# A change to a kernel

A Trainium2 kernel in Tile. Each change is traced through the code before it is run; then its result is given, and at the end why.

## The inputs

From the reference program:

~~~python
D_MODEL = 1024
BATCH = 1
SEQ = 256
DEPTH = 2
GRID_W = 64
CTX_LEN = 256
F32 = jnp.float32
N_EVEN = (DEPTH + 1) // 2
N_ODD = DEPTH // 2
A_HEADS = 4
A_DK = 128
A_DV = 128
A_WIDTH = A_HEADS * A_DK
A_CHUNK = 64
A_IN = 5 * A_WIDTH
B_HEADS = 8
B_KV_HEADS = 2
B_HEAD_DIM = 64
B_QW = B_HEADS * B_HEAD_DIM
B_KVW = B_KV_HEADS * B_HEAD_DIM
B_IN = B_QW + 2 * B_KVW
B_WINDOW = 128
B_BLOCK = 128
ROPE_BASE = 10000.0
EVEN_IN = A_IN + B_IN
EVEN_OUT = A_HEADS * A_DV + B_QW
C_GROUP = 16
C_GROUPS = 32
C_WIDTH = C_GROUP * C_GROUPS
C_STATE = 64
R_HEADS = 8
R_HEAD = 64
R_WIDTH = R_HEADS * R_HEAD
R_LORA_W = 64
R_LORA_A = 64
R_LORA_G = 128
R_SPLITS = (R_WIDTH, R_WIDTH, R_WIDTH, R_LORA_W, R_LORA_W, R_LORA_A, R_LORA_A, R_LORA_G)
R_IN = sum(R_SPLITS)
ODD_IN = C_WIDTH + R_IN
ODD_OUT = C_WIDTH + R_WIDTH
D_FF = 2816
N_EXPERTS = 8
TOP_K = 2
E_FF = 2816
DEEPNORM_ALPHA = (2 * DEPTH) ** 0.25
DEEPNORM_BETA = (8 * DEPTH) ** -0.25
LN_EPS = 1e-5
RWKV_GN_EPS = 64e-5
~~~

The reference program's inputs, by name, type and shape:

~~~text
x: float32 [1, 256, 1024]
c: float32 [1, 1024]
ctx: float32 [1, 256, 1024]
c_ctx: float32 [1024]
ada_w: float32 [2, 1024, 6144]
ada_b: float32 [2, 6144]
ln_g: float32 [2, 2, 1024]
ln_b: float32 [2, 2, 1024]
ev_w_in: float32 [1, 1024, 3328]
ev_w_out: float32 [1, 1024, 1024]
hg_lb: float32 [1, 512]
hg_norm_g: float32 [1, 512]
attn_sink: float32 [1, 8]
ffn_w_gate: float32 [1, 1024, 2816]
ffn_w_up: float32 [1, 1024, 2816]
ffn_w_down: float32 [1, 2816, 1024]
od_w_in: float32 [1, 1024, 2432]
od_w_out: float32 [1, 1024, 1024]
s5_lam_re: float32 [1, 2, 32, 64]
s5_lam_im: float32 [1, 2, 32, 64]
s5_log_dt: float32 [1, 2, 32]
s5_b_re: float32 [1, 32, 64, 16]
s5_b_im: float32 [1, 32, 64, 16]
s5_c_re: float32 [1, 32, 16, 64]
s5_c_im: float32 [1, 32, 16, 64]
s5_d: float32 [1, 512]
s5_glu_w: float32 [1, 512, 512]
rwkv_mu: float32 [1, 1920]
rwkv_w0: float32 [1, 2, 512]
rwkv_w2: float32 [1, 2, 64, 512]
rwkv_a0: float32 [1, 2, 512]
rwkv_a2: float32 [1, 2, 64, 512]
rwkv_g2: float32 [1, 128, 512]
rwkv_k_k: float32 [1, 512]
rwkv_k_a: float32 [1, 512]
rwkv_r_k: float32 [1, 8, 64]
rwkv_ln_g: float32 [1, 512]
rwkv_ln_b: float32 [1, 512]
moe_router_w: float32 [1, 1024, 8]
moe_router_b: float32 [1, 8]
moe_w_gate: float32 [1, 8, 1024, 2816]
moe_w_up: float32 [1, 8, 1024, 2816]
moe_w_down: float32 [1, 8, 2816, 1024]
~~~

## The kernel

This version passes the check below. Parts that the changes do not touch are left out, as marked.

~~~python
from contextlib import ExitStack
import numpy as np
import concourse.bass as bass
import concourse.tile as tile
from concourse import mybir
F32 = mybir.dt.float32
F32R = mybir.dt.float32r
I32 = mybir.dt.int32
U32 = mybir.dt.uint32
AF = mybir.ActivationFunctionType
OP = mybir.AluOpType
AX = mybir.AxisListType
PSUM = bass.MemoryType.PSUM
D = 1024
KB = 8
T = 512
FF = 2816
FB = 22
NE = 8
MRAW = 8
# ... lines 21 to 34 left out
def layout(inp):
# ... lines 36 to 46 left out
    for h in range(4):
        for s in (0, 512, 1024):
            order.append(np.arange(s + h * 128, s + h * 128 + 128))
        order.append(np.arange(1536 + h * 128, 1536 + h * 128 + 128))
    for h in range(4):
        order.append(np.arange(2048 + h * 128, 2048 + h * 128 + 128))
    for j in range(4):
        order.append(np.concatenate([np.arange(2560 + j * 64, 2560 + j * 64 + 64),
                                     np.arange(2560 + (4 + j) * 64, 2560 + (4 + j) * 64 + 64)]))
    order.append(np.arange(3072, 3200))
    order.append(np.arange(3200, 3328))
# ... lines 58 to 80 left out
    wg, wu = (f[n][0].reshape(NE, KB, 128, FF) for n in ("moe_w_gate", "moe_w_up"))
    wd = f["moe_w_down"][0].reshape(NE, FB, 128, D)
    up = []
    for c in range(6):
        f0, f1 = c * 512, min(c * 512 + 512, FF)
        for w in (wg, wu):
            ku = 4 if c < 5 else 8
            for k in range(0, KB, ku):
                up.append(w[:, k:k + ku, :, f0:f1].transpose(0, 2, 1, 3).reshape(NE, 128, 2048))
    dn = [wd[:, n:n + 2].transpose(0, 2, 1, 3).reshape(NE, 128, 2048) for n in range(0, FB, 2)]
    a["moe_w"] = np.stack(up + dn, 1)
    a["moe_router_w"] = f["moe_router_w"][0].reshape(KB, 128, NE).transpose(1, 0, 2)
# ... lines 93 to 101 left out
def constants():
# ... lines 103 to 110 left out
    neg[:, 0] = np.where(i[None] <= i[:, None], 0.0, -1e30)
    neg[:, 1] = np.where(i[None] >= i[:, None], 0.0, -1e30)
# ... lines 113 to 120 left out
    inv = (np.float32(10000.0) ** (-np.arange(16, dtype=np.float32) / np.float32(16))).astype(np.float32)
    ang = np.concatenate([(pos // 64).astype(np.float32)[:, None] * inv,
                          (pos % 64).astype(np.float32)[:, None] * inv], -1)
# ... lines 124 to 129 left out
    same = (i[:, None] // 64 == i[None] // 64)
# ... lines 131 to 143 left out
class Build:
# ... lines 145 to 150 left out
        if self.dumps is not None and name in self.a:
            self.nc.sync.dma_start(self.a[name], ap)
    def mm(self, out, lhsT, rhs, start, stop):
        self.nc.tensor.matmul(out, lhsT, rhs, start=start, stop=stop, skip_group_check=True)
# ... lines 155 to 157 left out
    def evac(self, out, in_):
        self.flip ^= 1
        if self.flip:
            self.nc.scalar.copy(out, in_)
        else:
            self.nc.vector.tensor_copy(out, in_)
    def split(self, pool, raw, shape, tag, bufs=None):
# ... lines 165 to 172 left out
            self.last_lo = self.nc.gpsimd.tensor_sub(lo, raw, hi.bitcast(F32)).ins
        return hi, lo
    def rstd(self, pool, var, n, eps, op=OP.add):
        V = self.nc.vector
        t = pool.tile([128, 4, n], F32, name="nwt", tag=f"nwt{n}", bufs=2)
        v, y, w, s = (t[:, i] for i in range(4))
# ... lines 179 to 187 stand in the diff
        raw = self.wraw.tile([128, kb, 128] if kb else [128, 2, 512], F32, name="wraw", tag="wraw")
        self.nc.sync.dma_start(raw, src)
        return raw
    def split_w(self, raw, shape):
        self.wsp.append(self.wsp.pop(0))
        return self.split(self.wsp[-1], raw, shape, "w")
    def gemm(self, out, raw, xh, xl, order=None):
# ... lines 195 to 197 left out
        for n, k in enumerate(order):
# ... lines 199 to 202 left out
    def rows(self, out, raws, act, tiles, first=True, last=True):
        for j, (n, raw) in enumerate(raws):
# ... lines 205 to 211 left out
    def gate_rows(self, pool, m, c, streams=(0, 1), bank=None):
        g = pool.tile([128, len(streams), D], F32, name="gb", tag="gb", bufs=1)
        for i, s in enumerate(streams):
# ... lines 215 to 221 left out
    def add_rows(self, pool, t, h, p, g, alpha=None, bufs=2):
        V = self.nc.vector
        hs = slice(h * 512, h * 512 + 512)
        x, z = self.x[t // 2][:, t % 2, hs], pool.tile([128, 512], F32, name="z", tag="z", bufs=bufs)
        V.tensor_mul(z, p, g[:, hs])
        if alpha is None:
            return V.tensor_add(x, x, z)
        V.scalar_tensor_tensor(x, x, alpha, z, op0=OP.mult, op1=OP.add)
    BANKS = dict(A=2, B=1, C=2, D=3)
# ... lines 231 to 234 left out
    def bank(self, use, name=None):
# ... lines 236 to 238 left out
        return self.ps.tile([128, 512], F32, name=name or use, tag=kind, bufs=self.BANKS[kind])
# ... lines 240 to 243 left out
    def psum_mx(self, name=None):
        return self.bank("mx", name)
    def psum_ax(self, name=None):
        return self.bank("ax", name)
    def run(self):
        tc, nc, a = self.tc, self.nc, self.a
        with ExitStack() as es:
            self.es = es
            self.per = es.enter_context(tc.tile_pool(name="per", bufs=1))
            self.ps = es.enter_context(tc.tile_pool(name="ps", bufs=1, space=PSUM))
# ... lines 254 to 256 left out
            self.wsp = [self.wes.enter_context(tc.tile_pool(name="wsp", bufs=2))]
            self.setup()
            if self.stop == 'rwkv':
                self.open_x()
                self.phase("dense")
                with tc.tile_pool(name="adap", bufs=1) as self.adap:
                    self.ada_bufs = 2
                    for _ in self.early():
# ... lines 265 to 268 left out
                with tc.tile_pool(name="hraw", bufs=1) as hr:
                    hs = self.make_h(self.new_h(), hr, self.x, lambda k, s: m[:, 8 + k, s:s + 1], lambda k, s: m[:, k, s:s + 1])
                self.save_x()
            else:
                hs, e1 = self.layer0()
            self.xes.close()
            self.layer1(hs, e1)
# ... lines 276 to 284 left out
    def setup(self):
        nc, a, per = self.nc, self.a, self.per
# ... lines 287 to 289 left out
        nc.gpsimd.iota(jp, pattern=[[1, 128]], base=0, channel_multiplier=-1)
# ... lines 291 to 309 left out
    def ada(self, l, chunks):
        nc, a = self.nc, self.a
        for n in chunks:
# ... lines 313 to 323 left out
            self.evac(row, p)
# ... lines 325 to 334 left out
    def ada_sums(self, l, chunks, streams):
        nc, a = self.nc, self.a
        ns = len(streams)
        for n in chunks:
            acc = self.adap.tile([128, ns, 512], F32, name="adas", tag="adar" if ns == 1 else "adas", bufs=1)
            for s in range(4):
                raw = self.adap.tile([128, 2, 512], F32, name="adaw", tag="adaw", bufs=self.ada_bufs)
                nc.sync.dma_start(raw, a["ada_w"][l, n, :, s * 2:s * 2 + 2])
                for k in range(2):
                    for i, st in enumerate(streams):
                        col = self.scol[:, s * 2 + k, st:st + 1]
                        if s == 0 and k == 0:
                            nc.scalar.activation(acc[:, i], raw[:, k], AF.Copy, scale=col)
# ... lines 348 to 353 left out
            for i, st in enumerate(streams):
# ... lines 355 to 358 left out
                nc.vector.reduce_sum(t, q.rearrange("p (b k) -> p b k", k=128), axis=AX.X)
# ... lines 360 to 364 left out
    def make_h(self, hs, rawp, tiles, scale, bias, streams=(0, 1), raws=None, bank=None, blocks=range(KB)):
        nc = self.nc
        V = nc.vector
# ... lines 368 to 391 left out
    def layer0(self):
# ... lines 393 to 403 left out
        hs = self.new_h()
# ... lines 405 to 411 left out
        yp = yes.enter_context(tc.tile_pool(name="yp", bufs=1))
# ... lines 413 to 415 left out
        mp = e2.enter_context(tc.tile_pool(name="mp", bufs=4, side="right"))
# ... lines 417 to 429 left out
        def ahead():
# ... lines 431 to 443 left out
        for _ in fill:
# ... lines 445 to 448 left out
        lp = e2.enter_context(tc.tile_pool(name="lnp", bufs=1, side="right"))
# ... lines 450 to 456 left out
        self.wsp.append(e2.enter_context(tc.tile_pool(name="wsq", bufs=2, side="right")))
        fill = self.early()
        hs, norm, tail = self.norm(lp, 0, 0, m, 24)
# ... lines 460 to 490 left out
        two = [up(f, slice(256, 512)) for f in range(2)]
# ... lines 492 to 496 left out
        for n, (f0, f1) in enumerate(parts):
# ... lines 498 to 507 left out
            if n == 3:
                for _ in fill:
                    pass
                hs, norm, tail = self.norm(lp, 0, 1, self.mod[1], 0)
# ... lines 512 to 523 left out
        for _ in tail((2, 3)):
# ... lines 525 to 566 left out
    def gla_head(self, mp, h, block, ahead=None):
        nc = self.nc
        V = nc.vector
# ... lines 570 to 572 left out
        nc.scalar.activation(q, pq, AF.Tanh, scale=0.5)
        V.scalar_tensor_tensor(q, q, 1.0, pq, op0=OP.add, op1=OP.mult)
# ... lines 575 to 630 left out
        S = [{}, {}]
# ... lines 632 to 649 left out
        nc.scalar.activation(gs, p, AF.Tanh, scale=0.5)
        V.scalar_tensor_tensor(gs, gs, 1.0, p, op0=OP.add, op1=OP.mult)
        po = self.psum_mx()
        for c in range(4):
            cs = slice(c * 128, c * 128 + 128)
            todo = [(att[:, cs], v[:, c])]
# ... lines 656 to 666 left out
        rs = self.rstd(mp, ss, 4, 1e-6)
# ... lines 668 to 677 left out
    def attention(self, mp, block):
        nc = self.nc
        V = nc.vector
# ... lines 681 to 703 left out
        h2 = lambda g: slice(g * 64, g * 64 + 64)
        for qt in range(4):
# ... lines 706 to 708 left out
            for j in range(4):
                ps = [self.psum_ax() for _ in range(2)]
# ... lines 711 to 740 left out
                po = self.psum_ax()
# ... lines 742 to 759 left out
    def norm(self, lp, l, i, m, c0, raws=None, rawp=None):
        nc = self.nc
        V = nc.vector
# ... lines 763 to 769 left out
        hs = self.new_h() if raws is None else None
        def norm(s):
            xt = [self.x[s][:, t] for t in range(2)]
            st = lp.tile([128, 2, 2, 6], F32, name="bst", tag="bst", bufs=2)
            mv = lp.tile([128, 2, 2], F32, name="mv", tag="mv", bufs=2)
# ... lines 775 to 779 left out
            rs = self.rstd(lp, mv[:, :, 1], 2, 1e-5)
            nb = lp.tile([128, 2], F32, name="nb", tag="nb", bufs=2)
# ... lines 782 to 785 left out
        def tail(tiles=range(4)):
# ... lines 787 to 796 left out
    def layer1(self, hs, e1):
# ... lines 798 to 801 left out
        yp = yes.enter_context(tc.tile_pool(name="yp1", bufs=1, side="right"))
# ... lines 803 to 832 left out
        before, inv = {}, {}
# ... lines 834 to 875 left out
        for n, _ in enumerate(units):
# ... lines 877 to 883 left out
        for _ in s5:
# ... lines 885 to 897 left out
        self.lnp = em.enter_context(tc.tile_pool(name="lnp1", bufs=1))
        mp = em.enter_context(tc.tile_pool(name="moe", bufs=1))
# ... lines 900 to 908 left out
        self.mraw = em.enter_context(tc.tile_pool(name="mraw", bufs=1, side="right"))
        self.ring = [self.mraw] * MRAW + [self.mx]
        first = [n for c in range(3) for n in [*range(c * 4, c * 4 + 4)] + ([20 + c * 2, 21 + c * 2] if c else [])]
        ahead = [self.moe_load(0, n) for n in first[:MRAW]]
        kp = em.enter_context(tc.tile_pool(name="mk", bufs=1, side="right"))
# ... lines 914 to 926 left out
        V = nc.vector
# ... lines 928 to 968 left out
        for n, _ in enumerate(fill()):
# ... lines 970 to 973 left out
        for _ in ops:
# ... lines 975 to 995 left out
        V = self.nc.vector
# ... lines 997 to 1014 left out
        V = nc.vector
        one = lambda n, shape: sp.tile(shape, F32, name=n, bufs=1)
# ... lines 1017 to 1066 left out
        V.scalar_tensor_tensor(t2, t2, 1.0, r, op0=OP.add, op1=OP.mult)
        poly(t3, t1, (2.443315711809948e-5, -1.388731625493765e-3, 4.166664568298827e-2, -0.5))
        V.tensor_scalar(t3, t3, 1.0, None, op0=OP.add)
        V.tensor_scalar(t1, k, -1.5, 0.25, op0=OP.add, op1=OP.mult)
        V.tensor_scalar(t1, t1, M, None, op0=OP.add)
        V.tensor_scalar(t1, t1, M, None, op0=OP.subtract)
        V.scalar_tensor_tensor(k, t1, -4.0, k, op0=OP.mult, op1=OP.add)
        odd, t5 = x, r
        V.tensor_scalar(odd, k, 1.0, None, op0=OP.is_equal)
        V.tensor_scalar(t5, k, 3.0, None, op0=OP.is_equal)
# ... lines 1077 to 1150 left out
    def s5_ops(self, sp):
        nc, a = self.nc, self.a
        V = nc.vector
# ... lines 1154 to 1161 left out
        for e in range(8):
            to, half = self.s5_dram[e // 2], e % 2
            ps = slice(e * 2, e * 2 + 2)
# ... lines 1165 to 1207 left out
    def s5(self, sp, yp):
        nc, a, tc = self.nc, self.a, self.tc
        V = nc.vector
        m4 = lambda n, shape: sp.tile(shape, F32, name=n, tag="m4", bufs=2)
        gl = []
        for e in range(8):
# ... lines 1214 to 1228 left out
            pv = self.psum_tp().rearrange("p (a d r c) -> p a d r c", a=2, d=2, r=2)
# ... lines 1230 to 1257 left out
            todo = []
# ... lines 1259 to 1306 left out
        V = self.nc.vector
        yh, yl = (y[:, b] for y in self.s_y)
        two = lambda x: x.rearrange("p (a b) -> p a b", b=64)
# ... lines 1310 to 1312 left out
    def rwkv_in(self, e1, rA, rB, block):
        nc, a, tc = self.nc, self.a, self.tc
        V = nc.vector
        rp = e1.enter_context(tc.tile_pool(name="rin", bufs=1))
# ... lines 1317 to 1354 left out
    def rwkv_prep(self, rA, rp, prep):
        nc, a = self.nc, self.a
        V = nc.vector
        one = lambda n, shape, p=rp: p.tile(shape, F32, name=n, bufs=1)
# ... lines 1359 to 1378 left out
        def lora(d, i):
# ... lines 1380 to 1385 left out
            rows = slice(d * 64, d * 64 + 64)
            ps = []
# ... lines 1388 to 1406 left out
        def decays(i):
            out = []
            for d in range(2):
# ... lines 1410 to 1412 left out
                nc.scalar.activation(od(aa, d), ch(pa), AF.Tanh, bias=half[:, 2 + d, i:i + 1], scale=0.5)
# ... lines 1414 to 1416 left out
                nc.scalar.activation(ex, cs, AF.Exp, scale=-0.5 * CW)
                nc.scalar.activation(cs, cs, AF.Exp, scale=0.5 * CW)
                out.append((aa, ex, cs))
            return out
        def keys(i):
            kk, sq = t2("rkk"), t2("rsk", bufs=1)
            nc.scalar.activation(kk, k[:, i], AF.Copy, scale=col[:, 0, i:i + 1])
            nc.scalar.square(sq, kk)
            p = self.psum_mx()
# ... lines 1426 to 1428 left out
            p = self.psum_mx()
# ... lines 1430 to 1433 left out
        def products(i, kk, parts):
            for d, (aa, ex, en) in enumerate(parts):
                X = rp.tile([128, 8, 4, 64], F32, name="rX", tag="rX", bufs=2)
# ... lines 1437 to 1439 left out
                V.tensor_mul(X[:, :, 0], ch(t), ch(en))
                V.scalar_tensor_tensor(X[:, :, 2, 1:], kko[:, :, 1:], -0.5, ch(ex)[:, :, :63], op0=OP.mult, op1=OP.mult)
                V.tensor_scalar(X[:, :, 2, 0:1], kko[:, :, 0:1], -0.5, None, op0=OP.mult)
                pg = self.psum_mx().rearrange("p (c t) -> p c t", t=64)
                for c in range(8):
                    for h in range(2):
                        hr = slice(h * 64, h * 64 + 64)
                        self.mm(pg[hr, c], X[hr, c, 0], X[hr, c, 2], True, True)
                G = t2("rG", [128, 8, 64], 1)
                V.tensor_mul(G, pg, tri[:, 0, None, :].to_broadcast([128, 8, 64]))
                nc.sync.dma_start(self.d_g[d, :, i].rearrange("c p t -> p c t"), G)
                nc.scalar.activation(aa, aa, AF.Identity, scale=ka[:, 0, i:i + 1], bias=ka[:, 1, i:i + 1])
                V.tensor_mul(ch(aa), ch(aa), od(k[:, i], d))
                V.tensor_mul(X[:, :, 1], ch(aa), ch(en))
                nc.scalar.copy(X[:, 4:, 3], od(ex, d)[:, 4:])
                V.tensor_copy(self.r_last[:, d, :, i:i + 1], ch(ex)[:, :, 63:64])
                dx = self.d_x[d][:, :, i].rearrange("c p x -> p c x")
                nc.sync.dma_start(dx[:, :4, :192], X[:, :4, :3].rearrange("p c s t -> p c (s t)"))
                nc.sync.dma_start(dx[:, 4:], X[:, 4:].rearrange("p c s t -> p c (s t)"))
# ... lines 1459 to 1462 left out
        for i in range(4):
            if i < 3:
                parts.append(decays(i + 1))
                prep(6 + i)
                kk.append(keys(i + 1))
            products(i, kk[i], parts[i])
    def rwkv_values(self, rB):
# ... lines 1470 to 1473 left out
        for t in range(4):
# ... lines 1475 to 1477 left out
            for d, x in enumerate((vt, rev)):
                pt = self.psum_mx()
# ... lines 1480 to 1484 left out
    TILES = [[(slice(0, 128), 64, 192)], [(slice(0, 64), 0, 64), (slice(64, 128), 192, 256)]]
    PLACE = {5: (0, slice(0, 64)), 6: (0, slice(64, 128)), 4: (1, slice(0, 64)), 7: (1, slice(64, 128))}
    def rwkv_gates(self, rV, rB):
        nc, a = self.nc, self.a
        V = nc.vector
        k, r, g2, col, bd = self.r_k, self.r_r, self.r_g2, self.rcol, self.bd
# ... lines 1491 to 1497 left out
        for n, pieces in enumerate(self.TILES):
            pg, pb = self.psum_mm(), self.psum_mx()
            f, c = self.r_f[:, n], self.r_c[:, n]
            for rows, t0, t1 in pieces:
                nc.sync.dma_start(c[rows], self.d_v[0][256 + t0:256 + t1])
                self.mm(pg[rows], self.r_tg[:, t0:t1], g2, True, True)
                for i in range(4):
                    self.mm(pb[rows, i * 2:i * 2 + 2], k[:, i, 256 + t0:256 + t1], bd[:, ::64], True, True)
            b = rV.tile([128, 8], F32, name="rbt", tag="rbt", bufs=2)
            nc.scalar.copy(f, pg)
            nc.scalar.copy(b, pb[:, :8])
# ... lines 1509 to 1513 left out
    def rwkv_inverse(self, es):
        nc = self.nc
        V = nc.vector
        rp = es.enter_context(self.tc.tile_pool(name="rinv", bufs=1, side="right"))
# ... lines 1518 to 1524 left out
        W = rp.tile([128, 32, 32], F32, name="rW", tag="rW", bufs=1)
        nc.scalar.copy(W, M[:, 0:32, 32:64].rearrange("p s t -> p t s"))
        nc.gpsimd.dma_start(dw[:, 32:64], W)
        P = rp.tile([128, 512], F32, name="rP", bufs=1)
        for m in (2, 4, 8, 16):
            nb = 32 // m
            step = 2 * m * 65
            def view(s0, t0, ns, nt):
                full = Mf[:, s0 * 64 + t0:]
                ap = full[:, 0:1]
                return bass.AP(tensor=ap.tensor, offset=ap.offset, ap=[ap.ap[0], [step, nb], [64, ns], [1, nt]])
            Pv = P[:, :nb * m * m].rearrange("p (b s t) -> p b s t", s=m, t=m)
            def tmp():
                t = rp.tile([128, 512], F32, name="rt", tag="rt", bufs=3)
                return t[:, :nb * m * m].rearrange("p (b s t) -> p b s t", s=m, t=m)
            bc = lambda ap, s, u: ap.to_broadcast([128, nb, s, u])
# ... lines 1541 to 1555 left out
        W = rp.tile([128, 32, 32], F32, name="rW", tag="rW", bufs=1)
        nc.scalar.copy(W, M[:, 0:32, 0:32].rearrange("p s t -> p t s"))
        nc.scalar.dma_start(dw[:, 0:32], W)
    SEQ = [[0, 1, 2, 3, 4, 5, 6, 7], [3, 2, 1, 0, 7, 6, 5, 4]]
    def unit_tiles(self, pool, apart=False):
        lk = pool.tile([128, 2, 4, 64], F32, name="lk", tag="lk", bufs=3 if apart else 6)
        zh = pool.tile([128, 4, 128], F32, name="zh", tag="zh", bufs=3 if apart else 6)
        return lk, zh
    def unit_before(self, i, d, rp, lk, zh, zp=None):
        nc = self.nc
        V = nc.vector
        tri = self.tri
        h2 = lambda h: slice(h * 64, h * 64 + 64)
        hi = h2(1)
        p128 = lambda n: self.psum_mx(n).rearrange("p (a b) -> p a b", a=4)
        ch = self.SEQ[d][i]
        lat = ch >= 4
        X = rp.tile([128, 4, 256], F32, name="uX", tag="uX", bufs=2)
        n = 256 if lat else 192
        nc.sync.dma_start(X[:, :, :n], self.d_x[d][ch][:, :, :n])
        if i:
            for h in range(2):
                nc.sync.dma_start(lk[h2(h), h], self.d_x[d][ch][h2(h), :, 128:192])
        bc = lambda ap: ap[:, None, :].to_broadcast([ap.shape[0], 4, 64])
        z = R = None
        if lat:
            t0 = (ch - 4) * 64
            r = self.r_r[:, :, t0:t0 + 64]
            R = zp.tile([128, 4, 64], F32, name="uRr", tag="uRr", bufs=6)
# ... lines 1585 to 1594 stand in the diff
            pg = p128(f"gram{d}{i}")[:, :, :64]
            for p in range(4):
                for h in range(2):
                    self.mm(pg[h2(1 - h), p], X[h2(h), p, 64:128], X[h2(h), p, 128:192], True, True)
            for h in range(2):
                V.tensor_mul(lk[h2(1 - h), h], pg[h2(1 - h)], bc(tri[h2(1 - h), 0]))
        if i < 7:
# ... lines 1602 to 1605 left out
            pt = p128(f"ztr{d}{i}")
            for p in range(4):
                self.mm(pt[:, p], X[:, p, 0:128], dl[:, p], True, True)
            nc.scalar.copy(zh, pt)
        return lk, z, zh, R
    def unit_inverse(self, rp, i, d):
        nc = self.nc
        ch = self.SEQ[d][i]
        Y = rp.tile([128, 4, 64], F32, name="uY", tag="uY", bufs=4)
        W = rp.tile([128, 4, 32], F32, name="uW", tag="uW", bufs=2)
        nc.scalar.dma_start(W, self.d_w[d, ch].rearrange("i p t -> p i t"))
# ... lines 1617 to 1632 stand in the diff
        V = nc.vector
        O = self.r_O = rp.tile([128, 2, 512], F32, name="rO", bufs=1)
        h2 = lambda h: slice(h * 64, h * 64 + 64)
        lo, hi = h2(0), h2(1)
        p64 = lambda n: self.psum_mm(n)[:, :256].rearrange("p (a b) -> p a b", b=64)
        heads = [(p, h) for p in range(4) for h in range(2)]
        new_state = lambda: rp.tile([128, 2, 4, 64], F32, name="uT", tag="uT", bufs=6)
        state = [new_state() for _ in range(2)]
        todo = [(i, d) for i in range(8) for d in range(2)]
        before = dict(done)
        def ahead(n0, n1):
# ... lines 1644 to 1662 stand in the diff
            vus, Rs, Ss = [], [], list(state)
            for d in range(2):
                ch, S = self.SEQ[d][i], state[d]
                vu = rp.tile([128, 4, 2, 64], F32, name="vu", tag="vu", bufs=4)
                dv = self.d_v[d][ch * 64:ch * 64 + 64].rearrange("t (p h v) -> t p h v", p=4, h=2)
                nc.sync.dma_start(vu[hi], dv)
                for h in range(2):
                    nc.sync.dma_start(S[h2(1 - h), h], dv[:, :, h])
                vus.append(vu)
            for d in range(2):
                lk, S = before[i, d][0], state[d]
                pq = p64(f"pq{d}{i}")
                for p, h in heads:
                    r = slice(0, 128) if i else h2(1 - h)
                    self.mm(pq[h2(h), p], lk[r, h, p], S[r, h, p], True, True)
                R = rp.tile([128, 4, 64], F32, name="uR", tag="uR", bufs=2)
                nc.scalar.copy(R, pq)
# ... lines 1680 to 1688 stand in the diff
                    zh, S, dec = before[i, d][2], state[d], self.r_last[:, d, self.SEQ[d][i]]
                    ph = p64(f"ph{d}{i}")
                    N = new_state()
                    t = None
                    if i:
# ... lines 1694 to 1702 stand in the diff
                            (V.tensor_copy if h else nc.scalar.copy)(N[h2(h), h], ph[h2(h)])
                    state[d] = N
                for d in range(2):
                    inv[i + 1, d] = self.unit_inverse(rp, i + 1, d)
            if left:
                outputs(*left)
            left = (i, Ss, vus) if lat else None
            if i < 3:
                ahead(2 * i + 6, 2 * i + 8)
            if i in (4, 5):
                ahead(2 * i + 4, 2 * i + 6)
            yield
        outputs(*left)
    def rwkv_finish(self, rp, yp, n):
        nc = self.nc
        V = nc.vector
        o = self.r_O[:, n].rearrange("p (h v) -> p h v", v=64)
        st = rp.tile([128, 8, 6], F32, name="ost", tag="ost", bufs=1)
        mv = rp.tile([128, 8, 2], F32, name="omv", tag="omv", bufs=1)
        for h in range(8):
            V.bn_stats(st[:, h], o[:, h])
            V.bn_aggr(mv[:, h], st[:, h])
        b8 = lambda x: x[:, :, None].to_broadcast([128, 8, 64])
        nc.gpsimd.tensor_sub(o, o, b8(mv[:, :, 0]))
        nc.gpsimd.tensor_mul(self.r_O[:, n], self.r_O[:, n], self.r_f[:, n])
        rs = self.rstd(rp, mv[:, :, 1], 8, 64e-5)
        V.tensor_mul(o, o, b8(rs))
        o = self.r_O[:, n]
        V.tensor_add(o, o, self.r_c[:, n])
        pt = self.psum_mx()
# ... lines 1733 to 1738 left out
    def route_consts(self, mp, op, m):
        nc, a = self.nc, self.a
        V = nc.vector
        one = lambda n, shape, dt=F32: mp.tile(shape, dt, name=n, bufs=1)
        self.rw = op.tile([128, KB, NE], F32, name="rw")
        nc.gpsimd.dma_start(self.rw, a["moe_router_w"])
        self.rb = op.tile([128, NE], F32, name="rbias")
        nc.gpsimd.dma_start(self.rb, a["moe_router_b"].to_broadcast([128, NE]))
        self.io8 = op.tile([128, NE], F32, name="io8")
        nc.gpsimd.iota(self.io8, pattern=[[1, NE]], base=0, channel_multiplier=0, allow_small_or_imprecise_dtypes=True)
        self.slots = one("slots", [128, 2, 128])
        nc.gpsimd.iota(self.slots, pattern=[[1, 256]], base=1000, channel_multiplier=0, allow_small_or_imprecise_dtypes=True)
        self.gate, self.place = (one(n, [128, 2, NE]) for n in ("gate", "place"))
        self.count = one("count", [1, 2, NE], I32)
# ... lines 1753 to 1757 left out
    def moe_route(self, mp, op, kp, m, out):
        nc, a = self.nc, self.a
        V = nc.vector
        before = kp.tile([128, 128], F32, name="before")
        nc.gpsimd.dma_start(before, a["c_before"])
        one = kp.tile([128, 1], F32, name="one")
        nc.gpsimd.memset(one, 1.0)
        on = one.to_broadcast([128, 128])
        sel = op.tile([128, 2, NE], F32, name="sel")
        w = op.tile([128, 2, 4, NE], F32, name="rtmp")
        ix = op.tile([128, 2, NE], U32, name="rix")
        raws = []
        next(out)
        def norm(t):
            x = self.x[1][:, t]
            st = op.tile([128, 2, 6], F32, name="st", tag="st", bufs=2)
            mv = op.tile([128, 2], F32, name="mv", tag="mv", bufs=2)
            for h in range(2):
                V.bn_stats(st[:, h], x[:, h * 512:h * 512 + 512])
            V.bn_aggr(mv, st)
            rs = self.rstd(op, mv[:, 1:2], 1, 1e-5)
            nb = op.tile([128, 1], F32, name="nb", tag="nb", bufs=2)
            V.scalar_tensor_tensor(nb, mv[:, 0:1], -1.0, rs, op0=OP.mult, op1=OP.mult)
            nc.scalar.activation(x[:, 512:], x[:, 512:], AF.Identity, bias=nb, scale=rs)
            V.tensor_scalar(x[:, :512], x[:, :512], mv[:, 0:1], rs, op0=OP.subtract, op1=OP.mult)
            raw = op.tile([128, KB, 128], F32, name="hraw", tag="wo", bufs=3)
            for h in range(2):
# ... lines 1785 to 1788 left out
                for k in range(4):
                    kk = h * 4 + k
                    ks = slice(k * 128, k * 128 + 128)
                    if h:
                        nc.scalar.activation(raw[:, kk], p[:, ks], AF.Identity, scale=self.sc[:, 0, kk:kk + 1], bias=self.sc[:, 1, kk:kk + 1])
                    else:
                        V.tensor_scalar(raw[:, kk], p[:, ks], self.sc[:, 0, kk:kk + 1], self.sc[:, 1, kk:kk + 1], op0=OP.mult, op1=OP.add)
            raws.append(raw)
        def router(t):
            raw = raws[t]
            pl = self.psum_ax()
            for k in range(KB):
                self.mm(pl[:, :NE], raw[:, k], self.rw[:, k], k == 0, k == KB - 1)
            lg, top, s0, s1 = (w[:, t, i] for i in range(4))
            V.tensor_add(lg, pl[:, :NE], self.rb)
# ... lines 1804 to 1810 left out
            if t:
                self.mm(pr[:, 0:NE], on, sel[:, 0], True, False)
            self.mm(pr[:, 0:NE], before, sel[:, t], t == 0, True)
            pl = self.place[:, t]
            V.scalar_tensor_tensor(pl, pr[:, 0:NE], 1000.0, sel[:, t], op0=OP.add, op1=OP.mult)
        def by_rows(t):
            raw = raws[t]
            th, tl = (kp.tile([128, D], F32R, name=f"ht{n}{t}") for n in "hl")
            for h in range(2):
                hs = slice(h * 512, h * 512 + 512)
# ... lines 1821 to 1823 left out
                nc.scalar.copy(th[:, hs], p)
                V.tensor_sub(tl[:, hs], p, th[:, hs].bitcast(F32))
# ... lines 1826 to 1832 left out
        def later():
            for t in range(2):
                lg, top, s0, s1 = (w[:, t, i] for i in range(4))
                V.tensor_scalar(top[:, 2:4], top[:, 0:2], top[:, 0:1], None, op0=OP.subtract)
# ... lines 1837 to 1842 left out
            pr = self.psum_mm()
            for n in range(2):
                self.mm(pr[:, 0:NE], on, sel[:, n], n == 0, n == 1)
            cf = op.tile([1, 2, NE], F32, name="countf")
            V.tensor_copy(cf[:, 0], pr[0:1, 0:NE])
# ... lines 1848 to 1853 stand in the diff
        self.nc.gpsimd.dma_start(gb.rearrange("p a d -> p (a d)"), self.a["ln_gb"][:, n * 2 * D:(n + 1) * 2 * D].to_broadcast([128, 2 * D]))
        return gb
    def factors(self, gb, c):
        nc = self.nc
        with self.tc.issue_after(self.last_lo):
# ... lines 1859 to 1864 left out
    def gate2(self, mp, m):
        nc = self.nc
        self.g2 = mp.tile([128, D], F32, name="g2")
        for h in range(2):
            pt = self.psum_tp()
            for k in range(4):
# ... lines 1871 to 1877 stand in the diff
        for t in range(2):
            V.tensor_scalar(dr[:, t], self.slots[:, base // 128], self.place[:, t, e:e + 1], None, op0=OP.is_equal)
        if base:
            rows = self.mraw.tile([128, 2048], F32, name="mraw", tag="mraw", bufs=MRAW)
        else:
            rows = mp.tile([128, D], F32, name="gr", tag="gr", bufs=1)
        for h in range(2):
            hs = slice(h * 512, h * 512 + 512)
            pt = self.psum_tp()
            for n in range(4):
                self.mm(pt, dr[:, n // 2], self.hk[n // 2][n % 2][:, hs], n == 0, n == 3)
            self.evac(rows[:, hs], pt)
        hg = [self.yp.tile([128, KB, 128], F32R, name=f"hg{n}", tag=f"y{n}", bufs=2) for n in "hl"]
        for h in range(2):
            pt = self.psum_tp()
            for k in range(4):
                self.tr(pt[:, k * 128:k * 128 + 128], rows[:, (h * 4 + k) * 128:(h * 4 + k) * 128 + 128])
            hh, hl = (x[:, h * 4:h * 4 + 4].rearrange("p a b -> p (a b)") for x in hg)
            nc.scalar.copy(hh, pt)
            V.tensor_sub(hl, pt, hh.bitcast(F32))
# ... lines 1898 to 1904 stand in the diff
        pool = self.mww.pop(0)
        self.mww.append(pool)
        return self.split(pool, raw, [128, 1024], "mw", self.mww.count(pool))
    def moe_load(self, e, n):
        pool = self.ring.pop(0)
        self.ring.append(pool)
# ... lines 1911 to 1917 stand in the diff
        todo = todo or {}
        def unit(n):
            raw = ahead.pop(0) if ahead else self.moe_load(e, n)
            if e == 0 and n == 3:
                self.lo_every = 1 << 30
            halves = []
            for h in range(2):
                halves.append(self.split_m(raw[:, h * 1024:h * 1024 + 1024]))
            return [[x[n_] for x in halves] for n_ in range(2)]
        def proj(n, width):
            p = self.psum_mm()
            ku = 2048 // width
            for i in range(KB // ku):
                wh, wl = unit(n + i)
                for part, w in ((0, wh), (1, wh), (0, wl)):
                    for k in range(ku):
                        kk = i * ku + k
                        hf, ws = divmod(k * width, 1024)
                        self.mm(p[:, :width], hg[part][:, kk], w[hf][:, ws:ws + width], kk == 0 and part == 0 and w is wh,
                                kk == KB - 1 and w is wl)
            return p
        dn = [self.psum_mx() for _ in range(2)]
        def down(c, parts):
            last = c == 5
            for i in range(1 if last else 2):
                wh, wl = unit(22 + c * 2 + i)
                for hs in ((0,), (1,)) if last else ((0, 1),):
                    for part, w in ((0, wh), (1, wh), (0, wl)):
                        for j in range(2):
                            fb = i * 2 + j
                            for h in hs:
                                self.mm(dn[h], parts[part][:, fb], w[j][:, h * 512:h * 512 + 512],
                                        c == 0 and fb == 0 and part == 0 and w is wh, last and fb == 1 and w is wl)
        before = None
        for c in range(6):
            width = 512 if c < 5 else 256
            n = c * 4
            pg = proj(n, width)
            if c == 0 and between:
                between()
            pu = proj(n + (2 if c < 5 else 1), width)
            x = mp.tile([128, 512], F32, name="ma", tag="ma", bufs=2)
            nc.scalar.activation(x[:, :width], pg[:, :width], AF.Silu)
# ... lines 1961 to 1964 left out
            ahw, alw = (mp.tile([128, 512], F32R, name=f"ma{n_}", tag=f"ma{n_}", bufs=3) for n_ in "hl")
# ... lines 1966 to 1968 left out
            if c in todo:
                todo[c]()
            if before is not None:
                down(*before)
            before = (c, (ah, al))
        down(*before)
        ys = []
# ... lines 1976 to 1983 stand in the diff
        def put(then=None):
# ... lines 1985 to 1992 stand in the diff
                    then(t)
        return scale, put
    def moe(self, tc, m, ahead, nxt):
        nc, a = self.nc, self.a
        V = nc.vector
        self.lo_every = 1
        scale = put = None
        self.gate2(self.mw, m)
        for e in range(NE):
            todo, cur = {}, nxt
            if e == 0:
                gb = self.norm_factors(2)
                todo.update({2: lambda: self.factors(gb, 0), 4: lambda: self.factors(gb, 512)})
            if e:
                todo[0] = put
# ... lines 2008 to 2023 stand in the diff
                    for f in self.expert(e, *self.expert_gather(e, 128)):
                        f()
            o = room()
            for t in range(2):
                self.norm_out(t, gb, o)
    def norm_out(self, t, gb, o):
        nc = self.nc
        V = nc.vector
        x, o, g, b = self.x[1][:, t], o[:, t], gb[:, 0], gb[:, 1]
        st = self.lnp.tile([128, 2, 6], F32, name="bst2", tag="bst2", bufs=2)
        mv = self.lnp.tile([128, 2], F32, name="mv2", tag="mv2", bufs=2)
        for h in range(2):
# ... lines 2036 to 2056 stand in the diff
           'rwkv_a0', 'rwkv_a2', 'rwkv_g2', 'rwkv_k_k', 'rwkv_k_a', 'rwkv_r_k', 'rwkv_ln_g', 'rwkv_ln_b',
           'moe_router_w', 'moe_router_b', 'moe_w_gate', 'moe_w_up', 'moe_w_down']
def kernel(**inputs):
    import concourse.bacc as bacc
    from concourse.bass_utils import run_bass_kernel_spmd
    nc = bacc.Bacc("TRN2", target_bir_lowering=False, num_devices=1)
# ... lines 2063 to 2071 left out
~~~

## The check

Each version is built for the chip and then run in the instruction-level simulator with its race detector on. The run must end, and the outputs must be finite and agree with the reference within bounds. A version can fail by a data race, a semaphore race, a deadlock, NaN or inf, wrong values, a read of memory that it has not written, or a refusal by the build. The simulator fills memory that was never written with NaN and refuses most reads of bytes that still belong to an earlier tile. Tile gives a tile its slot at its first write; tiles of one tag take their slots in the order in which the code first writes them, while other ready work may be reordered; a deadlock over slots is found when the kernel is built. The race detector takes semaphore waits and drains, with what follows from them, as order. Queue order serves between TensorE's matmuls and transposes, except in the row-tile case below; on another engine it does not order a compute instruction's write after an earlier compute instruction's read, whatever the distance. It also counts as data races, when nothing orders them, two engines on one PSUM bank and 32-partition quadrant, reads included; two matmuls from different row tiles of one tiling mode into one bank and quadrant; and two Pool instructions in which different Q7 cores both read or both write the same 16 partitions, the cores being counted from each operand's start partition. A wait on an engine's compute instruction covers its earlier compute instructions. Most reads of SBUF or PSUM bytes last written under another tensor's name are refused, padding included.

## Change 1, to the kernel above

~~~diff
--- before.py
+++ after.py
@@ -179,9 +179,14 @@
         V.tensor_scalar(v, var, eps, None, op0=op)
         V.tensor_scalar(s.bitcast(I32), v.bitcast(I32), 1, None, op0=OP.logical_shift_right)
         V.tensor_scalar(y.bitcast(I32), s.bitcast(I32), -1.0, 1597463007.0, op0=OP.mult, op1=OP.add)
+        if n == 1:
+            V.tensor_scalar(v, v, -0.5, None, op0=OP.mult)
         for _ in range(3):
-            V.tensor_mul(w, y, y)
-            V.scalar_tensor_tensor(w, w, -0.5, v, op0=OP.mult, op1=OP.mult)
+            if n == 1:
+                V.tensor_scalar(w, y, y, v, op0=OP.mult, op1=OP.mult)
+            else:
+                V.tensor_mul(w, y, y)
+                V.scalar_tensor_tensor(w, w, -0.5, v, op0=OP.mult, op1=OP.mult)
             V.scalar_tensor_tensor(y, w, 1.5, y, op0=OP.add, op1=OP.mult)
         return y
     def load_w(self, src, kb):
@@ -1585,10 +1590,11 @@
             nc.gpsimd.tensor_mul(R, X[:, :, 192:256], r)
             nc.gpsimd.tensor_copy(X[:, :, 192:256], R)
             z = zp.tile([128, 4, 2, 64], F32, name="uz", tag="uz", bufs=6)
-            for h in range(2):
-                pg = p128(f"gram{d}{i}")
-                for p in range(4):
-                    self.mm(pg[:, p], X[h2(h), p, 0:128], X[h2(h), p, 128:256], True, True)
+            pgs = [p128(f"gram{d}{i}") for _ in range(2)]
+            for p in range(4):
+                for h in range(2):
+                    self.mm(pgs[h][:, p], X[h2(h), p, 0:128], X[h2(h), p, 128:256], True, True)
+            for h, pg in enumerate(pgs):
                 V.tensor_mul(lk[h2(1 - h), h], pg[hi, :, 0:64], bc(tri[hi, 0]))
                 V.tensor_mul(z[:, :, h], pg[:, :, 64:128], bc(tri[:, 1 + d]))
         else:
@@ -1617,16 +1623,17 @@
         nc.scalar.dma_start(Y, self.d_y[d, ch].rearrange("i p t -> p i t"))
         pi = self.psum_mx(f"pi{d}{i}")[:, :256].rearrange("p (n a b) -> p n a b", n=2, a=4)
         pb = rp.tile([128, 4, 32], F32, name="uP", tag="uP", bufs=2)
+        r, o = ([slice(h * 64 + s, h * 64 + s + 32) for h in range(2)] for s in (32, 0))
+        for p in range(4):
+            for h in range(2):
+                self.mm(pi[o[h], 0, p], W[r[h], p], Y[r[h], p, 32:64], True, True)
         for h in range(2):
-            r, o = slice(h * 64 + 32, h * 64 + 64), slice(h * 64, h * 64 + 32)
-            for p in range(4):
-                self.mm(pi[o, 0, p], W[r, p], Y[r, p, 32:64], True, True)
-            self.evac(pb[o], pi[o, 0])
+            self.evac(pb[o[h]], pi[o[h], 0])
+        for p in range(4):
+            for h in range(2):
+                self.mm(pi[o[h], 1, p], W[o[h], p], pb[o[h], p], True, True)
         for h in range(2):
-            o = slice(h * 64, h * 64 + 32)
-            for p in range(4):
-                self.mm(pi[o, 1, p], W[o, p], pb[o, p], True, True)
-            self.evac(Y[o, :, 32:64], pi[o, 1])
+            self.evac(Y[o[h], :, 32:64], pi[o[h], 1])
         return Y
     def rwkv_units(self, ra, rp, done, inv, room):
         nc = self.nc
@@ -1644,19 +1651,21 @@
             for n in range(n0, n1):
                 before[todo[n]] = self.unit_before(*todo[n], ra, *room(n), rp)
         def outputs(i, Ss, vus):
-            for d in range(2):
-                n, rows = self.PLACE[self.SEQ[d][i]]
-                z, X, S, vu = before[i, d][1], before[i, d][3], Ss[d], vus[d]
-                for h in range(2):
-                    po = self.psum_mx(f"po{d}{i}")[:, :256].rearrange("p (a b) -> p a b", b=64)
-                    for p in range(4):
-                        self.mm(po[rows, p], z[:, p, h], vu[:, p, h], True, False)
-                        self.mm(po[rows, p], X[h2(h), p], S[h2(h), h, p], False, True)
-                    o = O[rows, n].rearrange("p (a h v) -> p a h v", a=4, h=2)[:, :, h]
-                    if (d == 0) == (self.SEQ[d][i] < 6):
-                        nc.scalar.copy(o, po[rows])
-                    else:
-                        V.tensor_add(o, o, po[rows])
+            po = [self.psum_mx(f"po{i}{h}")[:, :256].rearrange("p (a v) -> p a v", a=4) for h in range(2)]
+            where = [self.PLACE[self.SEQ[d][i]] for d in range(2)]
+            n = where[0][0]
+            assert where[1][0] == n
+            for k in range(2):
+                for p, h in heads:
+                    for d, (_, rows) in enumerate(where):
+                        l, r = ((before[i, d][1][:, p, h], vus[d][:, p, h]), (before[i, d][3][h2(h), p], Ss[d][h2(h), h, p]))[k]
+                        self.mm(po[h][rows, p], l, r, k == 0 and p == 0, k == 1)
+            for h in range(2):
+                o = O[:, n].rearrange("p (a h v) -> p a h v", a=4, h=2)[:, :, h]
+                if i < 6:
+                    nc.scalar.copy(o, po[h])
+                else:
+                    V.tensor_add(o, o, po[h])
         left = None
         for i in range(8):
             last, lat = i == 7, i >= 4
@@ -1680,9 +1689,9 @@
                 Rs.append(R)
             for d in range(2):
                 pz = p64(f"pz{d}{i}")
+                for p, h in heads:
+                    self.mm(pz[h2(h), p], inv[i, d][h2(h), p], Rs[d][h2(h), p], True, True)
                 for h in range(2):
-                    for p in range(4):
-                        self.mm(pz[h2(h), p], inv[i, d][h2(h), p], Rs[d][h2(h), p], True, True)
                     (V.tensor_copy if h else nc.scalar.copy)(vus[d][lo, :, h], pz[h2(h)])
             if not last:
                 for d in range(2):
@@ -1694,9 +1703,9 @@
                         t = rp.tile([128, 4, 64], F32, name="ulT", tag="ulT", bufs=2)
                         for h in range(2):
                             nc.gpsimd.tensor_mul(t[h2(h)], S[h2(h), h], dec[h2(h), :, None].to_broadcast([64, 4, 64]))
+                    for p, h in heads:
+                        self.mm(ph[h2(h), p], zh[:, p, h2(h)], vus[d][:, p, h], True, True)
                     for h in range(2):
-                        for p in range(4):
-                            self.mm(ph[h2(h), p], zh[:, p, h2(h)], vus[d][:, p, h], True, True)
                         if i:
                             V.tensor_add(N[h2(h), h], t[h2(h)], ph[h2(h)])
                         else:
@@ -1848,6 +1857,8 @@
             V.tensor_reduce(cf[:, 1, 0:1], cf[:, 0], axis=AX.X, op=OP.max)
             V.tensor_copy(self.count[:, 0], cf[:, 0])
             V.tensor_copy(self.count[:, 1, 0:1], cf[:, 1, 0:1])
+            self.most = nc.values_load(self.count[0:1, 1, 0:1], min_val=0, max_val=256,
+                                       skip_runtime_bounds_check_because="a count of 256 tokens")
         return later
     def norm_factors(self, n):
         gb = self.mw.tile([128, 2, D], F32, name="gb", tag="gb", bufs=1)
@@ -1871,7 +1882,7 @@
                 c = m[:, 40 + h * 4 + k, 1:2]
                 self.tr(pt[:, k * 128:k * 128 + 128], c.to_broadcast([128, 128]))
             nc.scalar.copy(self.g2[:, h * 512:h * 512 + 512], pt)
-    def expert_gather(self, e, base):
+    def expert_gather(self, e, base, exact=False):
         nc, mp = self.nc, self.gp
         V = nc.vector
         dr = mp.tile([128, 2, 128], F32R, name="dr", tag="dr", bufs=1)
@@ -1898,7 +1909,7 @@
         pt = self.psum_tp()
         for t in range(2):
             self.tr(pt[:, t * 128:t * 128 + 128], dr[:, t].bitcast(F32))
-        back = mp.tile([128, 256], F32R, name="back", tag="back", bufs=2)
+        back = mp.tile([128, 256], F32 if exact else F32R, name="back", tag="back", bufs=2)
         nc.scalar.copy(back, pt[:, :256])
         return hg, back
     def split_m(self, raw):
@@ -1911,7 +1922,7 @@
         raw = pool.tile([128, 2048], F32, name="mraw", tag="mraw", bufs=self.ring.count(pool))
         self.nc.sync.dma_start(raw, self.a["moe_w"][e, n])
         return raw
-    def expert(self, e, hg, back, ahead=(), todo=None, between=None):
+    def expert(self, e, hg, back, ahead=(), todo=None, between=None, exact=False):
         nc, mp = self.nc, self.mw
         V = nc.vector
         ahead = list(ahead)
@@ -1976,8 +1987,11 @@
         def scale():
             for h in range(2):
                 y = mp.tile([128, 512], F32, name="my", tag="ma", bufs=2)
+                V.tensor_mul(y, dn[h], self.g2[:, h * 512:h * 512 + 512])
+                if exact:
+                    ys.append((y,))
+                    continue
                 yh, yl = (mp.tile([128, 512], F32R, name=f"my{n_}", tag=f"ma{n_}", bufs=3) for n_ in "hl")
-                V.tensor_mul(y, dn[h], self.g2[:, h * 512:h * 512 + 512])
                 nc.scalar.copy(yh, y)
                 V.tensor_sub(yl, y, yh.bitcast(F32))
                 ys.append((yh, yl))
@@ -1985,8 +1999,8 @@
             for t in range(2):
                 for h in range(2):
                     ps = self.psum_tp()
-                    for n_ in range(2):
-                        self.mm(ps, back[:, t * 128:t * 128 + 128], ys[h][n_], n_ == 0, n_ == 1)
+                    for n_, y in enumerate(ys[h]):
+                        self.mm(ps, back[:, t * 128:t * 128 + 128], y, n_ == 0, n_ == len(ys[h]) - 1)
                     o = self.x[1][:, t, h * 512:h * 512 + 512]
                     V.scalar_tensor_tensor(o, ps, self.gate[:, t, e:e + 1], o, op0=OP.mult, op1=OP.add)
                 if then is not None:
@@ -2008,16 +2022,15 @@
             if e + 1 < NE:
                 def gather(e=e):
                     nonlocal nxt
-                    nxt = self.expert_gather(e + 1, 0)
+                    nxt = self.expert_gather(e + 1, 0, e + 2 == NE)
                 todo[3] = gather
-            scale, put = self.expert(e, *cur, ahead if e == 0 else (), todo, scale)
+            scale, put = self.expert(e, *cur, ahead if e == 0 else (), todo, scale, e + 1 == NE)
         gb = self.norm_factors(3)
         room = lambda: self.mx.tile([128, 2, D], F32, name="o", tag="mraw", bufs=1)
         o = room()
         scale()
         put(lambda t: self.norm_out(t, gb, o))
-        most = nc.values_load(self.count[0:1, 1, 0:1], min_val=0, max_val=256, skip_runtime_bounds_check_because="a count of 256 tokens")
-        with tc.If(most > 128):
+        with tc.If(self.most > 128):
             for e in range(NE):
                 n = nc.values_load(self.count[0:1, 0, e:e + 1], min_val=0, max_val=256, skip_runtime_bounds_check_because="a count of 256 tokens")
                 with tc.If(n > 128):
@@ -2036,21 +2049,16 @@
             V.bn_stats(st[:, h], x[:, h * 512:h * 512 + 512])
         V.bn_aggr(mv, st)
         rs = self.rstd(self.lnp, mv[:, 1:2], 1, 1e-5)
-        if t == 0:
-            nb = self.lnp.tile([128, 1], F32, name="nb2")
-            V.scalar_tensor_tensor(nb, mv[:, 0:1], -1.0, rs, op0=OP.mult, op1=OP.mult)
+        to = self.a["out"].rearrange("(a b) d -> a b d", b=64)
         for h in range(2):
             hs = slice(h * 512, h * 512 + 512)
-            if t == 0 and h == 0:
-                nc.scalar.activation(o[:, hs], x[:, hs], AF.Identity, bias=nb, scale=rs)
-                nc.gpsimd.tensor_mul(o[:, hs], o[:, hs], g[:, hs])
-                nc.gpsimd.tensor_add(o[:, hs], o[:, hs], b[:, hs])
+            V.scalar_tensor_tensor(o[:, hs], x[:, hs], mv[:, 0:1], g[:, hs], op0=OP.subtract, op1=OP.mult)
+            V.scalar_tensor_tensor(o[:, hs], o[:, hs], rs, b[:, hs], op0=OP.mult, op1=OP.add)
+            if t == 0:
+                nc.sync.dma_start(self.a["out"][64:192, hs], o[:, hs])
             else:
-                V.scalar_tensor_tensor(o[:, hs], x[:, hs], mv[:, 0:1], g[:, hs], op0=OP.subtract, op1=OP.mult)
-                V.scalar_tensor_tensor(o[:, hs], o[:, hs], rs, b[:, hs], op0=OP.mult, op1=OP.add)
-            to = self.a["out"][:, hs]
-            to = to.rearrange("(a b) d -> a b d", b=64)[::3] if t else to[64:192]
-            (nc.sync if h else nc.scalar).dma_start(to, o[:, hs])
+                nc.sync.dma_start(to[0, :, hs], o[0:64, hs])
+                nc.scalar.dma_start(to[3, :, hs], o[64:128, hs])
 _INPUTS = ['x', 'c', 'ctx', 'c_ctx', 'ada_w', 'ada_b', 'ln_g', 'ln_b', 'ev_w_in', 'ev_w_out', 'hg_lb', 'hg_norm_g',
            'attn_sink', 'ffn_w_gate', 'ffn_w_up', 'ffn_w_down', 'od_w_in', 'od_w_out', 's5_lam_re', 's5_lam_im',
            's5_log_dt', 's5_b_re', 's5_b_im', 's5_c_re', 's5_c_im', 's5_d', 's5_glu_w', 'rwkv_mu', 'rwkv_w0', 'rwkv_w2',
~~~

### Trace

1. Hunks in order.
- `rstd`: for `n == 1`, `v` is scaled by -0.5 once and `w` comes from one `tensor_scalar` with two pointer scalars; tag `nwt1`.
- `unit_before`, latent branch: two `mx` tiles `pgs` live together, `h` innermost.
- `unit_inverse`: `h` innermost inside the one PSUM tile `pi`, evacuations after.
- `outputs`: two `mx` tiles `po[h]`, both directions in each, new start flags, whole-tile copy or add into `r_O`.
- `pz`, `ph`: all eight matmuls before the evacuations.
- `later`: `values_load` of `count` moved here as `self.most`.
- `expert_gather`, `expert`, `scale`, `put`, `moe`: flag `exact` for e = 7; `back` in F32, `y` (tag `ma`) feeds the matmul unsplit.
- `norm_out`: VectorE only, new output DMAs.

2. `rstd`. The seed lines read `v` before `V.tensor_scalar(v, v, -0.5, ...)`; Tile tracks that write after read. Then w = y·y·(-0.5v), as in the old two instructions, and y = (w + 1.5)·y. With n = 1, `y` and `v` are [128, 1] fp32 views, both scalars of one dtype, all starting at partition 0. Only `y` is returned.

3. `pgs`. The rule at stake: two matmuls from different row tiles of one tiling mode must not share bank and quadrant when nothing orders them. The Trainium skill, "PSUM — Partial Sum Buffer", says software has to synchronise such writes. `X[h2(h), ...]` puts h = 0 on row tile 0 and h = 1 on row tile 64, each writing 128 partitions. The trips run (p0,h0) into `pgs[0]`, (p0,h1) into `pgs[1]`, up to (p3,h1). Two live tiles sit in two banks, so each bank sees one row tile. Do two `mx` slots exist at once? `bank` maps uses to kinds in lines left out; `dn = [self.psum_mx() for _ in range(2)]` holds two through a whole expert, which needs at least 2. The readers of `pgs[0]` do not need a third tile.

4. `pi`, stage 0. r = [32:64, 96:128], o = [0:32, 64:96]. h = 0: row tile 32, output quadrant 0. h = 1: row tile 96, output quadrant 2. Different row tiles, one bank, different quadrants. Columns are p·32 to p·32+32, every matmul has start and stop, and a start clears bits, not data.

5. `pi`, stage 1. h = 0 uses row tile 0 into quadrant 0, columns 128 to 256; h = 1 uses row tile 64 into quadrant 2. Quadrant 0 was written by row tile 32 in stage 0, so is that pair ordered? Each stage 1 matmul reads `pb[o[h], p]`, written by `self.evac(pb[o[h]], pi[o[h], 0])`, which reads all four stage 0 results of that h. That is a semaphore chain from TensorE through the evacuating engine back to TensorE. The same wait keeps the evacuation's PSUM read off the stage 1 write in that quadrant. The two evacuations on ScalarE and VectorE read quadrants 0 and 2.

6. `outputs`, indices. i = 4: chunks 4 and 7, PLACE (1, 0:64) and (1, 64:128). i = 5: chunks 5 and 6, (0, 0:64) and (0, 64:128). i = 6: chunks 6 and 5, (0, 64:128) and (0, 0:64). i = 7: chunks 7 and 4, (1, 64:128) and (1, 0:64). The assert holds, and the two directions fill all 128 partitions of `po[h][:, :256]`, so the whole-tile read meets written bytes. The old condition copied for d = 0 at chunks 4, 5 and d = 1 at chunks 7, 6, which is i = 4, 5; `i < 6` matches. i = 6 adds onto n = 0 (copied at i = 5), i = 7 onto n = 1 (copied at i = 4).

7. `outputs`, flags. For k = 0, p = 0, each (h, d) has start set: it clears the bits of bank `po[h]` on the two quadrants of `rows`, and the other direction's start touches the other two. `heads` runs p outermost, so all four starts precede p = 1. For p = 1 to 3 the matmul has no start, finds columns 64p to 64p+64 clear and overwrites. For k = 1 every column is set and the matmul adds. This is the first idiom the PSUM page names: start on the first matmul only, disjoint columns. Does the check object to the group shape? `mm` passes `skip_group_check=True`.

8. `outputs`, row tiles. k = 0 contracts 128 rows with 64 output partitions; k = 1 contracts `h2(h)`, 64 rows. Bank `po[h]` sees only row tile h·64 in the 64-row mode, and the 128-row matmuls are another tiling mode, for which queue order serves. The Trainium skill, "TensorE: Matmul & The Clock Gate", states that matmuls start and end in program order. Slot reuse between tiles goes through the release after the PSUM reader.

9. `pz` and `ph`. `pz`: row tile h·64 writes quadrants of `h2(h)`, disjoint for the two h. `ph`: `zh[:, p, h2(h)]` contracts all 128 rows, one row tile. ScalarE reads partitions 0:64 and VectorE 64:128, both after the matmuls they depend on.

10. `self.most`. `V.tensor_copy(self.count[:, 1, 0:1], ...)` writes the element on the line above the load, under the same name. `count` is a `bufs=1` tile with no later printed write. The call of `later` is left out. The registers now stay live across eight experts; the Trainium skill does not say how many there are, so this stays an open risk.

11. `exact`. `gather` at e = 6 passes `e + 2 == NE`, true, for expert 7; `expert` gets `e + 1 == NE` at e = 7. So F32 `back` meets F32 `y`, and the calls inside `tc.If` keep the defaults, F32R on both sides. F32 and F32R are the same size under tag `back`. `len(ys[h])` = 1 gives start and stop together, N = 512.

12. Tag `ma`, 2 slots. Expert 7 writes six `x` tiles, then `scale()` writes `y` for h = 0, 1, both now held until `put` has run t = 0 and t = 1. Each takes the slot of an `x` whose readers come before `down`. `put` and `norm_out` ask for no `ma` tile, so nothing waits on a slot that `put` must free. The next `ma` tile comes inside the `If`, after `put`.

13. `norm_out`. o = (x - mean)·g, then o·rs + b, the formula of the old else branch; operands start at partition 0. t = 0 writes rows 64:192. For t = 1 `to[0]` is rows 0:64 and `to[3]` rows 192:256, the old `[::3]` blocks, from `o[0:64]` and `o[64:128]`. All destinations are disjoint within a pass. The rewrite inside the `If` follows a block scheduled as a unit. The removed ScalarE and GpSimd lines carried only their own chain on `o`.

14. Weighing. No fault certain on any schedule was found. The riskiest new access is the shared start in `po[h]`, closed by `k == 0 and p == 0` with per-direction quadrants; next is the row-tile change in `pi`, closed by the read of `pb`. Possible faults remain a register shortage from the early load and a slot cycle on `mx` with paired tiles. The forecast is a pass.

Verdict before the run: it passes the check (chance of passing: 77 in 100).

### Result

The version passed the check. It also gave the right result on a Trainium2 chip.

## Why change 1 passed

A near version failed with a data race:

~~~text
PsumBankConflict: PSUM bank conflict (core 0): PE WRITE(po4_11142) and the earlier PE WRITE(po4_11142) both use PSUM bank 5, partitions 0-31, and nothing orders them: the earlier instruction is PE instruction #5185 and engine PE is only synchronized with PE instructions through #5143. PSUM collision: two Tensor Engine matmuls from different row tiles (stationary operands at SBUF partitions 0 and 64, tiling mode 64x64) write the same PSUM bank quadrant (partitions 0-63 and 0-63) without ordering. The PE array runs different row tiles of one tiling mode concurrently; on trn2 this is NRT error 1004 (PSUM_COLLISION) at 4 or more fp32 columns per matmul and silently wrong sums at 1-2 columns.
[cut]
~~~

From that version to this one:

~~~diff
--- before.py
+++ after.py
@@ -1652,6 +1652,5 @@
                 before[todo[n]] = self.unit_before(*todo[n], ra, *room(n), rp)
         def outputs(i, Ss, vus):
-            po = self.psum_mx(f"po{i}")
-            pv = po.rearrange("p (a h v) -> p a h v", a=4, h=2)
+            po = [self.psum_mx(f"po{i}{h}")[:, :256].rearrange("p (a v) -> p a v", a=4) for h in range(2)]
             where = [self.PLACE[self.SEQ[d][i]] for d in range(2)]
             n = where[0][0]
@@ -1661,9 +1660,11 @@
                     for d, (_, rows) in enumerate(where):
                         l, r = ((before[i, d][1][:, p, h], vus[d][:, p, h]), (before[i, d][3][h2(h), p], Ss[d][h2(h), h, p]))[k]
-                        self.mm(pv[rows, p, h], l, r, k == 0 and p == 0 and h == 0, k == 1)
-            if i < 6:
-                nc.scalar.copy(O[:, n], po)
-            else:
-                V.tensor_add(O[:, n], O[:, n], po)
+                        self.mm(po[h][rows, p], l, r, k == 0 and p == 0, k == 1)
+            for h in range(2):
+                o = O[:, n].rearrange("p (a h v) -> p a h v", a=4, h=2)[:, :, h]
+                if i < 6:
+                    nc.scalar.copy(o, po[h])
+                else:
+                    V.tensor_add(o, o, po[h])
         left = None
         for i in range(8):
~~~

The weakest place is the k = 1 pass of `outputs`. There the stationary operand is `before[i, d][3][h2(h), p]`, 64 partitions from 0 for h = 0 and from 64 for h = 1, with 64 output partitions `rows`. `heads` alternates h for each p, so the two row tiles are issued close together with only queue order between them.

The rule is in the message and in the Trainium skill, "PSUM — Partial Sum Buffer": writes from different row tiles of one tiling mode into one bank and quadrant collide unless software orders them. The two agree on error 1004 at 4 or more fp32 columns; these matmuls write 64.

The near version had one tile, `po = self.psum_mx(f"po{i}")`, and wrote `pv[rows, p, h]`. Both heads landed on the same `rows` of one bank, apart only in columns. The message names that pair: two PE writes to `po4_11142`, bank 5, stationary operands at partitions 0 and 64, mode 64x64, partitions 0-63.

The line that prevents it is `po = [self.psum_mx(f"po{i}{h}")... for h in range(2)]`: two live tiles, two banks, one 64x64 row tile each. The original code also took a new `po` per h. With a bank per head, the start flag `k == 0 and p == 0` clears each bank's bits once per direction's quadrants. The near version on a chip: not run.

The trace in hindsight. Step 8 decided it: "Bank `po[h]` sees only row tile h·64 in the 64-row mode", the property the near version lacked. Step 9 is false in one point: for `ph` with i above 0, `V.tensor_add` on VectorE reads both halves, and ScalarE reads 0:64 only in `pz` and in `ph` at i = 0; the order after the matmuls holds either way. Step 14 ranked the shared start flag and `pi` as riskiest and omitted the per-head tiles, where the near version failed.

Step 3 rested on left-out lines for the `mx` slot count, inferring at least 2 from `dn`; step 10 on the left-out call of `later`; step 12 on left-out readers of `x`. The pass settles both open doubts: the early `values_load` built, and the paired `mx` tiles formed no slot cycle. The chip run supports the start-flag idiom of step 7.

To carry over. When accumulation groups are merged into one PSUM tile or their loops are interleaved, list for each matmul the start partition of its stationary operand and the bank and quadrant it writes. Two row tiles of one tiling mode on the same bank and quadrant need separate tiles, or a wait or an explicit drain between them; disjoint columns do not separate them.
